# A change to a kernel

A Trainium2 kernel in raw Bass. Each change is traced through the code before it is run; then its result is given, and at the end why.

## The inputs

From the reference program:

~~~python
D_MODEL = 2048
BATCH = 1
SEQ = 256
DEPTH = 1
HEAD_DIM = 64
MOBA_HEADS = 16
MOBA_BLOCK = 256
MOBA_TOPK = 3
MOBA_Q_CHUNK = 128
SWA_Q_HEADS = 16
SWA_KV_HEADS = 4
SWA_WINDOW = 128
SWA_BLOCK = 128
N_GROUPS = 4
EXPERTS_PER_GROUP = 8
N_EXPERTS = N_GROUPS * EXPERTS_PER_GROUP
EXPERT_TOP_K = 2
D_EXPERT = D_MODEL // 4
MOE_BLOCK = 128
RMS_EPS = 1e-6
MOBA_W = MOBA_HEADS * HEAD_DIM
SWA_Q_W = SWA_Q_HEADS * HEAD_DIM
SWA_KV_W = SWA_KV_HEADS * HEAD_DIM
IN_SIZES = [MOBA_W, MOBA_W, MOBA_W, SWA_Q_W, SWA_KV_W, SWA_KV_W, D_MODEL, D_MODEL]
IN_COLS = sum(IN_SIZES)
kernel_name = "hybrid_moba_swa_sink_hiermoe_block"
_drawn_inputs = setup_inputs
def setup_inputs(seed: int = 0) -> dict:
    key = jax.random.key(seed)
    ks = jax.random.split(key, 20)
    L, D = DEPTH, D_MODEL
    f32 = jnp.float32
    nrm = lambda k, shape, fan_in: jax.random.normal(k, shape, f32) * fan_in ** -0.5
    gain = lambda k: 1.0 + 0.05 * jax.random.normal(k, (L, D), f32)
    return {
        "x": jax.random.normal(ks[0], (BATCH, SEQ, D), f32),
        "c": jax.random.normal(ks[1], (BATCH, D), f32),
        "w_ada": 0.5 * nrm(ks[2], (L, D, 6 * D), D),
        "b_ada": 0.02 * jax.random.normal(ks[3], (L, 6 * D), f32),
        "g_pre_mix": gain(ks[4]),
        "g_post_mix": gain(ks[5]),
        "w_in": nrm(ks[6], (L, D, IN_COLS), D),
        "swa_sinks": 0.5 * jax.random.normal(ks[7], (L, SWA_Q_HEADS), f32),
        "w_o_moba": nrm(ks[8], (L, MOBA_W, D), MOBA_W),
        "w_o_swa": nrm(ks[9], (L, SWA_Q_W, D), SWA_Q_W),
        "w_out": nrm(ks[10], (L, D, D), D),
        "g_pre_ffn": gain(ks[11]),
        "g_post_ffn": gain(ks[12]),
        "w_router_group": nrm(ks[13], (L, D, N_GROUPS), D),
        "b_router_group": 0.01 * jax.random.normal(ks[14], (L, N_GROUPS), f32),
        "w_router_expert": nrm(ks[15], (L, D, N_EXPERTS), D),
        "b_router_expert": 0.01 * jax.random.normal(ks[16], (L, N_EXPERTS), f32),
        "w_gate": nrm(ks[17], (L, N_EXPERTS, D, D_EXPERT), D),
        "w_up": nrm(ks[18], (L, N_EXPERTS, D, D_EXPERT), D),
        "w_down": nrm(ks[19], (L, N_EXPERTS, D_EXPERT, D), D_EXPERT),
    }
def setup_inputs(seed=0):
    import zlib
    import numpy as np
    out = dict(_drawn_inputs(seed))
    spreads = {}
    factors = {'g_post_ffn': 4.168}
    for name, (base, spread) in spreads.items():
        noise = np.random.default_rng([zlib.crc32(name.encode()), seed]).standard_normal(out[name].shape)
        drawn = base * np.exp(spread * noise) if base else spread * noise
        out[name] = __import__('jax').numpy.asarray(drawn.astype(out[name].dtype))
    for name, factor in factors.items():
        out[name] = (out[name] * factor).astype(out[name].dtype)
    return out
~~~

## The kernel

This version passes the check below. Parts that the changes do not touch are left out, as marked.

~~~python
import concourse.bass as bass
from concourse import mybir
F32 = mybir.dt.float32
F32R = mybir.dt.float32r
I32 = mybir.dt.int32
ALU = mybir.AluOpType
ACT = mybir.ActivationFunctionType
AX = mybir.AxisListType
P = 128
D = 2048
T = 256
TT = T // P
KB = D // P
NB = 512
DB = D // NB
# ... lines 16 to 20 left out
GROUPS, PER_GROUP = 4, 8
E = GROUPS * PER_GROUP
FE = 512
CAP = 64
# ... lines 25 to 33 left out
def decoder_block(nc, x, c, w_ada, b_ada, g_pre_mix, g_post_mix, w_in, swa_sinks, w_o_moba, w_o_swa, w_out,
                  g_pre_ffn, g_post_ffn, w_router_group, b_router_group, w_router_expert, b_router_expert,
                  w_gate, w_up, w_down, out):
    base = 16512
    def place(name, shape, dtype, at):
        return nc.alloc_sbuf_tensor_at(name, shape, dtype, offset=base + at)
    RING, V, XRES, SM = 0, 131072, 186368, 202752
    ring = place("ring", [P, 8, SLOT], F32, RING)
    xres = place("xres", [P, TT, D], F32, XRES)
    U0 = 65536
    hT_hi = place("hT_hi", [P, KB, T], F32R, U0)
    hT_lo = place("hT_lo", [P, KB, T], F32R, U0 + 16384)
    w_hi = place("w_hi", [P, SPLITS, NB], F32R, U0 + 32768)
    w_lo = place("w_lo", [P, SPLITS, NB], F32R, U0 + 40960)
    gates = place("gates", [P, TT, 2 * D], F32, U0 + 49152)
    gateA, gateB = gates[:, :, 0:D], gates[:, :, D:2 * D]
    xn = place("xn", [P, TT, KB, P], F32, U0 + 49152)
    qz = place("qz", [P, 2, 2, T], F32, XRES)
# ... lines 52 to 58 left out
    qk = place("qk", [P, 24, T], F32, V + 16384)
    vA = place("vA", [P, TT, HEADS * HD], F32, V + 40960)
    kB = place("kB", [P, KV, T], F32, V + 49152)
    vB = place("vB", [P, TT, KV * HD], F32, V + 53248)
    xnT = place("xnT", [P, KB, T], F32, V)
    yp = place("yp", [P, TT, KB, P], F32, V + 16384)
    y2 = place("y2", [P, TT, D], F32, V + 16384)
# ... lines 66 to 74 stand in the diff
    ye = place("ye", [P, D], F32, V + 40960)
    pick = place("pick", [P, TT, 2, CAP], F32, V + 49152)
    send = place("send", [P, T], F32, V + 50176)
    act = place("act", [P, 2, T], F32, V + 51200)
    actT = place("actT", [P, 2, 2, P], F32, V + 53248)
    mb = place("mb", [P, NB], F32, SM)
# ... lines 81 to 85 left out
    ident = place("ident", [P, P], F32, SM + 7680)
    msum_flat = place("msum", [P, 6 * KB], F32, SM + 8192)
    msum = msum_flat[:, :].rearrange("p (v k) -> p v k", k=KB)
    badac_flat = place("badac", [P, 6 * KB], F32, SM + 8576)
    badac = badac_flat[:, :].rearrange("p (v k) -> p v k", k=KB)
    gains_flat = place("gains", [P, 4 * KB], F32, SM + 8960)
    gains = gains_flat[:, :].rearrange("p (v k) -> p v k", k=KB)
# ... lines 93 to 98 stand in the diff
    nslope = place("nslope", [P, HEADS + 2], F32, SM + 9824)
    sink = place("sink", [P, HEADS], F32, SM + 9920)
    sel = place("sel", [P, 1], F32, SM + 10048)
    nsink = place("nsink", [P, HEADS], F32, SM + 9984)
    iota = place("iota", [P, T], F32, SM)
    wtok = place("wtok", [P, TT, 36], F32, SM + 1024)
    rank = place("rank", [P, TT, 34], F32, SM + 1312)
    wr = place("wr", [P, KB, 36], F32, SM + 1600)
    rbias = place("rbias", [P, 36], F32, SM + 3904)
    lg = place("lg", [P, TT, 36], F32, SM + 4064)
# ... lines 109 to 116 left out
    slot = place("slot", [P, 36], F32, SM + 5536)
    wsel = place("wsel", [P, 2], F32, SM + 5824)
    desc = place("desc", [P, E], F32, SM + 5696)
    upper = place("upper", [P, P], F32, SM + 6144)
    ones = place("ones", [P, P], F32, SM + 6656)
# ... lines 122 to 127 stand in the diff
    cmpj = place("cmpj", [P, 8, E], F32, V + 40960)
    eidf = place("eidf", [P, 8], F32, SM + 7552)
    bank = [nc.alloc_psum_tensor(f"bank{i}", [P, NB], F32) for i in range(8)]
    mod_rows = nc.dram_tensor("mod_rows", [4, D], F32, kind="Internal").ap()
    ada_v = w_ada[0].rearrange("(p h k) n -> p h k n", p=P, h=2)
# ... lines 133 to 142 left out
    def sem(name):
        return nc.alloc_semaphore(name)
    loaded = [sem(f"slot{s}_loaded") for s in range(8)]
    x_loaded, sink_loaded, rows_loaded, c_loaded, x_again = map(sem, (
        "x_loaded", "sink_loaded", "rows_loaded", "c_loaded", "x_again"))
    rows_T, cols_ready, vecs_T, vecs_rowed = map(sem, ("rows_T", "cols_ready", "vecs_T", "vecs_rowed"))
    c_sig, cond_ready, const_ready = map(sem, ("c_sig", "cond_ready", "const_ready"))
    ssq_done, inv_ready, rstd_ready = map(sem, ("ssq_done", "inv_ready", "rstd_ready"))
    xn_ready, xT_done, xT_evac = map(sem, ("xn_ready", "xT_done", "xT_evac"))
# ... lines 152 to 159 stand in the diff
        "pt_done", "pt_evac", "pv_done", "o_scaled", "ot_done", "ot_evac"))
# ... lines 161 to 168 stand in the diff
    acc_zero, picked, slots_done, slots_evac, got_done, got_evac = map(sem, (
        "acc_zero", "picked", "slots_done", "slots_evac", "got_done", "got_evac"))
    gu_half, sig_done, act_ready, aT_done, aT_evac = map(sem, (
        "gu_half", "sig_done", "act_ready", "aT_done", "aT_evac"))
    y_done, y_evac, send_ready, comb_done, comb_added = map(sem, (
        "y_done", "y_evac", "send_ready", "comb_done", "comb_added"))
    ov_go, ov_pick, ov_got, ov_in, ov_gu, ov_sig, ov_act, ov_aT, ov_aTe, ov_y, ov_ye, ov_comb = (
        sem(f"over_{n}") for n in ("go", "pick", "got", "in", "gu", "sig", "act", "aT", "aTe", "y", "ye", "comb"))
    acc_final, fin_ready, stored = sem("acc_final"), sem("fin_ready"), sem("stored")
# ... lines 178 to 180 left out
    C_GATES, C_O = 50, 82
    U_BLOCKS = 2 * KB
    U_GATES = U_BLOCKS + 7 * KB
    U_IN_END = U_GATES + 8 * KB
# ... lines 185 to 190 stand in the diff
        return ORDER[m % 8], m // 8 + 1
    def front(c):
        return c % 4, 16 * (c // 4 + 1)
    block = nc.Block()
    block.__enter__()
    @block.sync
    def _(sp):
# ... lines 198 to 202 left out
        def cols(v, hf, at):
            return v[:, hf, :, bass.ds(at, NB)]
        sp.dma_start(xres[:, :, :], x_v).then_inc(x_loaded, 16)
        for n in range(C_BLOCKS):
# ... lines 207 to 213 left out
            if part < 4:
                load(n % 4, cols(ada_v, part % 2, (part // 2) * D + q * NB))
            else:
                sp.dma_start(ring[:, n % 4, :].rearrange("p (k n) -> p k n", k=4),
                             in_q[:, q, :, COL_QA:COL_QA + 2 * NB]).then_inc(loaded[n % 4], 16)
        def in_block(n, col, sa, ada_to, split_to, last_split=True):
# ... lines 220 to 233 left out
        for b0, n, col in ((1, 1, COL_KA + NB), (2, 2, COL_QB), (4, 2, COL_VA)):
# ... lines 235 to 256 left out
        for n in range(16):
# ... lines 258 to 260 left out
            else:
                sp.wait_ge(split_ready, U_IN_END + 8 * (n - 3))
# ... lines 263 to 277 left out
        def expert_step(i, first):
            for m in range(24):
# ... lines 280 to 286 left out
                elif m < 6:
                    sp.wait_ge(split_used, U_END + CREDIT)
# ... lines 289 to 305 left out
        for t in range(TT):
            sp.wait_ge(fin_ready, t + 1)
            sp.dma_start(out_t[t], xres[:, t, :]).then_inc(stored, 16)
        sp.wait_ge(stored, 16 * TT)
    @block.gpsimd
    def _(pool):
# ... lines 312 to 332 left out
        pool.dma_start(sink[:, :], swa_sinks[0:1, :].broadcast_to([P, HEADS])).then_inc(sink_loaded, 16)
# ... lines 334 to 348 left out
        pool.dma_start(mod_rows.rearrange("v (k p) -> (v k) p", p=P), vrow[:, :]).then_inc(rows_stored, 16)
        pool.wait_ge(o_scaled, 17)
        pool.wait_ge(ot_evac, 17)
        pool.dma_start(xres[:, :, :], x_v).then_inc(x_again, 16)
        nc.gpsimd.iota(iota[:, :], pattern=[[1, T]], base=0, channel_multiplier=0,
# ... lines 354 to 358 left out
        nc.gpsimd.memset(ones[:, :], 1.0)
        nc.gpsimd.memset(upper[:, :], 1.0)
        pool.drain()
        for t in range(TT):
            nc.gpsimd.iota(wtok[:, t, 34:35], pattern=[[0, 1]], base=t * P, channel_multiplier=1,
                           allow_small_or_imprecise_dtypes=True)
# ... lines 365 to 373 stand in the diff
        for nb in range(DB):
            pool.wait_ge(gated, nb + 1)
            for t in range(TT):
                nc.gpsimd.tensor_tensor(
                    yp[:, t, nb * 4:(nb + 1) * 4, :],
                    gateA[:, t, nb * NB:(nb + 1) * NB].rearrange("p (k q) -> p k q", k=4),
                    gateB[:, t, nb * NB:(nb + 1) * NB].rearrange("p (k q) -> p k q", k=4), ALU.add)\
# ... lines 381 to 389 stand in the diff
    @block.scalar
    def _(sc_e):
        a = nc.scalar
        a_copy = lambda o, i_: a.activation(o, i_, ACT.Copy)
        def squares(n, src, buf):
            for t in range(TT):
                last = a.activation(buf, src[:, t, :], ACT.Square, accum_out=ssq[:, n, t:t + 1])
                sc_e.drain()
            last = sc_e.drain().then_inc(ssq_done, 1)
            sc_e.wait_ge(inv_ready, n + 1)
            a.activation(rstd[:, n, :], inv[:, n, :], ACT.Sqrt).then_inc(rstd_ready, 1)
# ... lines 401 to 408 left out
        squares(0, xres, gateA[:, 0, :])
        def ada_out(m):
            sc_e.wait_ge(ada_half, m * 2 + 2)
            sc_e.wait_ge(col_done, m + 1)
            a_copy(mb[:, :], bank[2][:, :]).then_inc(ada_evac, 1)
        def col_out(m, n):
            sc_e.wait_ge(col_done, m + 2)
            a_copy(msum_flat[:, bass.ds(n * 4, 4)], bank[2][:, 0:4]).then_inc(col_evac, 1)
        sc_e.sem_inc(col_evac, 1)
        for q in range(QUARTERS):
# ... lines 419 to 422 left out
            for k in range(4 * q, 4 * q + 4):
                if k % 4 == 0:
                    sc_e.wait_ge(xT_evac, 8)
                a.activation(xnT[:, k, :], xnT[:, k, :], ACT.Identity, bias=msum[:, 0, k:k + 1],
                             scale=colA[:, k:k + 1]).then_inc(xnT_mod, 1)
        def block_out(u_end, dst, banks=(0, 1), func=ACT.Copy):
            sc_e.wait_ge(split_used, u_end + CREDIT)
# ... lines 430 to 432 left out
        for n in range(2):
            block_out(U_BLOCKS, lambda t: qk[:, 4 * n + 2 * t:4 * n + 2 * t + 2, :].rearrange("p a t -> p (a t)"),
                      banks=((0, 1), (3, 4))[n])
# ... lines 436 to 447 left out
        sc_e.wait_ge(split_used, U_GATES + CREDIT)
# ... lines 449 to 452 left out
        a_copy(vB[:, :, :], bank[1][:, :].rearrange("p (t n) -> p t n", t=TT)).then_inc(block_evac, 1)
# ... lines 454 to 458 left out
        def exps(R, r, i):
# ... lines 460 to 462 left out
            for hh in range(2):
                for t, cut in ((0, t0), (1, t1)):
                    last = a.activation(sc[:, b, hh, cut], sc[:, b, hh, cut], ACT.Exp, scale=0.125,
                                        bias=nm[:, b, hh, t:t + 1], accum_out=den[:, b, hh, t:t + 1])
                if b == 1:
                    head = i * 4 + ((r // 2) * 2 + hh)
                    a.activation(esink[:, b, hh, :], nm[:, b, hh, :], ACT.Exp,
                                        bias=sink[:, bass.ds(head, 1)])
            sc_e.drain().then_inc(exped, 1)
        def pt_out(R, hh):
            sc_e.wait_ge(pt_done, R * 2 + (hh + 3))
            sc_e.wait_ge(pv_done, R * 2 + hh)
            a_copy(pT[:, hh, :], bank[5][:, 0:3 * P]).then_inc(pt_evac, 1)
        def ot_out(R, r, i):
            blk = i * 2 + (r // 2 + (0 if r % 2 == 0 else 16))
            sc_e.wait_ge(ot_done, R + 2)
            a_copy(qk[:, bass.ds(blk, 1), :].rearrange("p a t -> p (a t)"), bank[7][:, 0:T]).then_inc(ot_evac, 1)
        exps(0, 0, 0)
        with sc_e.Fori(0, 4) as i:
            for r in range(4):
# ... lines 483 to 491 left out
                if r % 2 == 1:
                    sc_e.wait_ge(split_used, i * 32 + (U_GATES + 16 * (r // 2 + 1) + CREDIT))
                    for t in range(TT):
                        last = a.activation(gates[:, t, bass.ds(i * 2 * NB + (r // 2) * NB, NB)], bank[t][:, :],
                                            ACT.Copy)
                    last.then_inc(block_evac, 1)
        sc_e.wait_ge(vecs_T, 1)
        a_copy(vrow[:, :], bank[2][0:4 * KB, 0:P]).then_inc(vecs_rowed, 1)
        sc_e.wait_ge(block_evac, 17)
        for nb in range(DB):
            for t in range(TT):
                cut = gates[:, t, :].rearrange("p (m n) -> p m n", m=2)[:, :, nb * NB:(nb + 1) * NB]
                last = a.activation(cut, cut, ACT.Sigmoid)
            last.then_inc(gate_ready, 1)
        for g in range(8):
            t, kq = g // 4, g % 4
            sc_e.wait_ge(yT_done, g + 1)
            a_copy(hT_hi[:, 4 * kq:4 * kq + 4, t * P:(t + 1) * P],
                   bank[g % 4][:, :].rearrange("p (k q) -> p k q", k=4)).then_inc(yT_hi, 1)
# ... lines 511 to 537 stand in the diff
                sc_e.wait_ge(aT_done, r + 1)
                a.activation(act[:, e, :], bank[e][:, 0:T], ACT.Sigmoid).then_inc(sig_done, 1)
            gather_out(r + 1)
            sc_e.wait_ge(aT_done, r + 2)
            a_copy(actT[:, :, :, :].rearrange("p e c s -> p (e c s)"), bank[2][:, :]).then_inc(aT_evac, 1)
            for nb in range(DB):
                sc_e.wait_ge(y_done, r * 4 + (nb + 1))
                sc_e.wait_ge(comb_done, r * 8 + (2 * nb + 2))
                a_copy(ye[:, nb * NB:(nb + 1) * NB], bank[3 + nb % 2][:, :]).then_inc(y_evac, 1)
        with sc_e.Fori(0, E // 4) as i:
            for x2 in range(2):
                pair(i * 2 + x2)
        sc_e.wait_ge(tables_ready, 2)
        n_over = sc_e.value_load(whole[0:1, 8:9], min_val=0, max_val=MAX_OVER)
        with sc_e.If(n_over > 0):
# ... lines 553 to 561 stand in the diff
                sc_e.wait_ge(ov_aT, j + 1)
                a_copy(actT[:, 0, :, :].rearrange("p c s -> p (c s)"), bank[2][:, 0:T]).then_inc(ov_aTe, 1)
                sc_e.wait_ge(ov_y, j + 1)
                for nb in range(DB):
                    last = a_copy(ye[0:CAP, nb * NB:(nb + 1) * NB], bank[3 + nb][0:CAP, :])
                last.then_inc(ov_ye, 1)
        sc_e.wait_ge(acc_final, 1)
        squares(3, acc, dump[:, :])
    @block.tensor
    def _(pe):
        mm, tr = nc.tensor.matmul, nc.tensor.transpose
        pe.sem_inc(split_used, CREDIT)
# ... lines 574 to 580 left out
        def ada(m, at):
            pe.wait_ge(col_evac, m + 1)
            for hf, (s, count) in enumerate(at):
                pe.wait_ge(loaded[s], count)
                for kk in range(8):
                    k = hf * 8 + kk
                    g = kk % 4
                    last = mm(bank[2][32 * g:32 * g + 32, :], condb[:, k, :], ring[:, s, kk * NB:(kk + 1) * NB],
                              start=(k < 4), stop=(k >= 12))
                last.then_inc(ada_half, 1)
        def col(m):
            pe.wait_ge(ada_evac, m + 1)
            for q in range(4):
                last = mm(bank[2][:, q:q + 1], mb[:, q * P:(q + 1) * P], sel[:, :], start=True, stop=True)
            last.then_inc(col_done, 1)
        def split_mm(o_of, hi, lo, k, b, start, stop):
            for t in range(TT):
                cut = slice(t * P, (t + 1) * P)
# ... lines 599 to 601 left out
            last.then_inc(split_used, 1)
        def split_mm_T(outs, k, b, start, stop):
            for blk in range(4):
                o = outs[blk // 2][:, (blk % 2) * T:(blk % 2 + 1) * T]
                cut = slice(blk * P, (blk + 1) * P)
# ... lines 607 to 610 left out
            last.then_inc(split_used, 1)
# ... lines 612 to 614 left out
        tr(bank[7][:, P:P + 4 * KB], grow[:, :], ident[0:4 * KB, 0:4 * KB]).then_inc(rows_T, 1)
        pe.wait_ge(cond_ready, 1)
        for q in range(QUARTERS):
            for part in range(2):
                ada(2 * q + part, [front(5 * q + 2 * part), front(5 * q + 2 * part + 1)])
                if q == 0 and part == 0:
                    for g in range(8):
                        t, kq = g // 4, g % 4
# ... lines 623 to 654 left out
        for k in range(KB):
# ... lines 656 to 659 left out
            for blk in range(2):
                o = bank[0][:, blk * T:(blk + 1) * T]
                cut = slice(blk * P, (blk + 1) * P)
# ... lines 663 to 665 left out
            for t in range(TT):
                o = bank[1][:, t * T:(t + 1) * T]
                cut = slice(t * P, (t + 1) * P)
# ... lines 669 to 671 left out
            last.then_inc(split_used, 1)
# ... lines 673 to 675 left out
        def scores(R, r, i):
# ... lines 677 to 679 left out
            for hh in range(2):
                o = bank[SB[hh]]
                q0, q1 = qz[:, b, hh, 0:P], qz[:, b, hh, P:T]
                if b == 0:
                    kk = i * 2 + (8 + r // 2)
# ... lines 685 to 724 left out
        with pe.Fori(0, 4) as i:
            for half in range(2):
# ... lines 727 to 731 left out
                for w in range(2):
# ... lines 733 to 742 left out
                    if w == 0:
                        col(m)
# ... lines 745 to 747 left out
        pe.wait_ge(vecs_ready, 1)
        pe.wait_ge(col_evac, ADA_BLOCKS + 1)
        tr(bank[2][0:4 * KB, 0:P], vecs[:, :, :].rearrange("p v k -> p (v k)"), ident[:, :]).then_inc(vecs_T, 1)
# ... lines 751 to 753 left out
        for nb in range(DB):
            if nb >= 2:
                pe.wait_ge(gated, nb - 1)
            for m in range(2):
                pe.wait_ge(oT_split, m + 1)
                outs = bank[4 * (nb % 2) + 2 * m:4 * (nb % 2) + 2 * m + 2]
                for kk in range(8):
                    pe.wait_ge(split_ready, U_IN_END + nb * 16 + m * 8 + kk + 1)
                    b = kk % SPLITS
                    split_mm(lambda t: outs[t][:, :], hT_hi, hT_lo, m * 8 + kk, b, kk == 0, kk == 7)
        pe.wait_ge(y_added, DB * TT)
        pe.wait_ge(gated, DB)
        for g in range(8):
            t, kq = g // 4, g % 4
            if g >= 4:
                pe.wait_ge(yT_ready, g - 3)
            for q in range(4):
                last = tr(bank[g % 4][:, q * P:(q + 1) * P], yp[:, t, 4 * kq + q, :], ident[:, :])
# ... lines 772 to 798 stand in the diff
        pe.wait_ge(rconst_ready, 1)
        mm(bank[5][:, 0:E], upper[:, :], em[:, 0, :], start=True, stop=True)
        mm(bank[5][:, E:2 * E], ones[:, :], em[:, 0, :], start=True, stop=False)
        mm(bank[5][:, E:2 * E], upper[:, :], em[:, 1, :], start=False, stop=True)
        mm(bank[5][:, 2 * E:3 * E], ones[:, :], em[:, 0, :], start=True, stop=False)
        mm(bank[5][:, 2 * E:3 * E], ones[:, :], em[:, 1, :], start=False, stop=True).then_inc(rank_done, 1)
        def gather(r1, first=False):
            pe.wait_ge(picked, r1 + 1)
            if not first:
                pe.wait_ge(got_evac, r1 * 4)
            for t in range(TT):
                last = mm(bank[7][:, 0:36], pick[:, t, :, :].rearrange("p e s -> p (e s)"), wtok[:, t, :],
# ... lines 811 to 823 stand in the diff
        gather(0, first=True)
        def uses(s, i3, more):
            return i3 * 48 + 16 * (FRONT_USES[s] + more)
        def gate_up(slots, o, got):
            for hf in range(2):
# ... lines 829 to 832 left out
                for kk in range(8):
                    k = hf * 8 + kk
                    for g in range(2):
                        last = mm(o[CAP * g:CAP * g + CAP, :].rearrange("p (m n) -> p m n", m=2), got(k),
                                  both[:, :, kk, g * T:(g + 1) * T], start=(k == 0), stop=(k == KB - 1))
                yield last
        def pair(r, i, x2):
            for e in range(2):
                pe.wait_ge(act_ready, r * 2 + (e + 1))
                if e == 0:
                    pe.wait_ge(got_evac, r * 4 + 4)
                sl = [(e_chunk(12 * x2 + 4 * e + q)[0],
                       uses(e_chunk(12 * x2 + 4 * e + q)[0], i, e_chunk(12 * x2 + 4 * e + q)[1])) for q in range(4)]
                for last in gate_up(sl, bank[e], lambda k: xeT[:, k, CAP * e:CAP * e + CAP]):
                    last.then_inc(gu_half, 1)
            gather(r + 1)
            for e in range(2):
# ... lines 850 to 852 left out
                for cb in range(2):
                    last = tr(bank[2][:, (2 * e + cb) * P:(2 * e + cb + 1) * P], act[:, e, cb * P:(cb + 1) * P],
# ... lines 855 to 889 left out
        with pe.If(n_over > 0):
            pe.wait_ge(got_evac, 4 * (E // 2 + 1))
            with pe.Fori(0, n_over) as j:
# ... lines 893 to 895 left out
                for k in range(KB):
                    for t in range(TT):
                        last = mm(bank[5 + k // 8][:, (k % 8) * CAP:(k % 8 + 1) * CAP], h[:, t, k, :],
# ... lines 899 to 903 left out
                for last in gate_up(sl, bank[0], lambda k: xeT[:, k, 0:CAP]):
# ... lines 905 to 907 left out
                for cb in range(2):
                    last = tr(bank[2][:, cb * P:(cb + 1) * P], act[:, 0, cb * P:(cb + 1) * P], ident[:, :])
# ... lines 910 to 913 left out
                for nb in range(DB):
                    for g in range(2):
                        for cb in range(2):
                            last = mm(bank[3 + nb][0:CAP, :], actT[:, 0, cb, CAP * g:CAP * g + CAP],
                                      ring[:, ORDER[4 + g], cb * D + nb * NB:cb * D + (nb + 1) * NB],
# ... lines 919 to 921 left out
                for nb in range(DB):
                    for t in range(TT):
                        last = mm(bank[2 * nb + t][:, :], send[0:CAP, t * P:(t + 1) * P],
                                  ye[0:CAP, nb * NB:(nb + 1) * NB], start=True, stop=True)
                last.then_inc(ov_comb, 1)
# ... lines 927 to 934 stand in the diff
            dve.wait_ge(rstd_ready, n + 1)
        dve.sem_inc(biased, 1)
        dve.sem_inc(o_scaled, 1)
        dve.sem_inc(act_ready, 2)
        dve.sem_inc(comb_added, 2)
        dve.wait_ge(const_ready, 1)
        v.tensor_reduce(sel[:, :], ident[:, 0:97:32], AX.X, ALU.add)
        dve.wait_ge(c_sig, 1)
        v.tensor_tensor(cc[:, 2, :], cc[:, 0, :], cc[:, 1, :], ALU.mult)
        dve.drain()
        v.tensor_copy(condb[:, :, :], cc[:, 2, :].unsqueeze(2).broadcast_to([P, KB, 32])).then_inc(cond_ready, 1)
# ... lines 946 to 952 stand in the diff
        for g in range(8):
            t, kq = g // 4, g % 4
            dve.wait_ge(xT_done, g + 1)
            v.tensor_copy(xnT[:, 4 * kq:4 * kq + 4, t * P:(t + 1) * P],
                          bank[5 + g % 2][:, :].rearrange("p (k q) -> p k q", k=4)).then_inc(xT_evac, 1)
        def split_steps(s, count, u, k0=0, k1=8):
            if k0 == 0:
                dve.wait_ge(loaded[s], count)
            hi_of = lambda k: w_hi[:, k % SPLITS, :]
            for k in range(k0, k1 + 1):
                if k < k1:
                    dve.wait_ge(split_used, u + (k + 1))
                    v.tensor_copy(hi_of(k), ring[:, s, k * NB:(k + 1) * NB]).then_inc(hi_done, 1)
                if k > k0:
                    dve.wait_ge(hi_done, u + k)
                    v.tensor_tensor(w_lo[:, (k - 1) % SPLITS, :], ring[:, s, (k - 1) * NB:k * NB],
                                    hi_of(k - 1).bitcast(F32), ALU.subtract).then_inc(split_ready, 1)
        for q in range(QUARTERS):
            cut = slice(4 * q, 4 * q + 4)
            dve.wait_ge(col_evac, 2 * q + 3)
            v.tensor_tensor(msum[:, 0:2, cut], msum[:, 0:2, cut], badac[:, 0:2, cut], ALU.add)
            dve.drain()
            v.scalar_tensor_tensor(colA[:, cut], msum[:, 1, cut], 1.0, gains[:, 0, cut], ALU.add, ALU.mult)\
                .then_inc(colA_ready, 1)
            dve.wait_ge(xnT_mod, 4 * (q + 1))
            v.tensor_copy(hT_hi[:, cut, :], xnT[:, cut, :])
            dve.drain()
            v.tensor_tensor(hT_lo[:, cut, :], xnT[:, cut, :], hT_hi[:, cut, :].bitcast(F32), ALU.subtract)\
                .then_inc(hT_ready, 1)
            split_steps(*front(5 * q + 4), 8 * q)
# ... lines 983 to 992 left out
        def bias_max(R, r, i):
# ... lines 994 to 1007 left out
            if b == 0:
                v.tensor_scalar(nm[:, b, :, :], mx[:, b, :, :], -0.125, None, ALU.mult).then_inc(nm_ready, 1)
# ... lines 1010 to 1042 left out
        for n, m, g in ((0, 2, 1), (3, 5, 3)):
            v.tensor_tensor(vecs[:, n, :], msum[:, m, :], gains[:, g, :], ALU.mult)
        v.tensor_copy(vecs[:, 1, :], msum[:, 3, :])
        v.scalar_tensor_tensor(vecs[:, 2, :], msum[:, 4, :], 1.0, gains[:, 2, :], ALU.add, ALU.mult)
        dve.drain().then_inc(vecs_ready, 1)
        dve.wait_ge(ot_evac, 17)
        dve.wait_ge(split_used, U_IN_END + CREDIT)
        for m in range(2):
            src = qk[:, 16 * m:16 * m + 8, :]
            cut = slice(8 * m, 8 * m + 8)
            v.tensor_copy(hT_hi[:, cut, :], src)
            dve.drain()
            v.tensor_tensor(hT_lo[:, cut, :], src, hT_hi[:, cut, :].bitcast(F32), ALU.subtract).then_inc(oT_split, 1)
        def gate_out(nb):
            dve.wait_ge(gate_ready, nb + 1)
            dve.wait_ge(split_used, U_IN_END + 16 * (nb + 1) + CREDIT)
            for m, gt in ((0, gateA), (1, gateB)):
                for t in range(TT):
                    cut = gt[:, t, nb * NB:(nb + 1) * NB]
                    last = v.tensor_tensor(cut, cut, bank[4 * (nb % 2) + 2 * m + t][:, :], ALU.mult)
            last.then_inc(gated, 1)
        for n in range(8):
            split_steps(*front(C_O + n), U_IN_END + 8 * n, 0, 4)
            if n % 2 == 0 and n > 0:
                gate_out(n // 2 - 1)
            split_steps(*front(C_O + n), U_IN_END + 8 * n, 4, 8)
        gate_out(DB - 1)
        for g in range(8):
            t, kq = g // 4, g % 4
            dve.wait_ge(yT_hi, g + 1)
# ... lines 1073 to 1096 stand in the diff
            v.tensor_tensor(tmp, vals, wide(top, n), ALU.is_equal)
            dve.drain()
            v.tensor_tensor(tmp, tmp, order.unsqueeze(1).broadcast_to([P, TT, n]), ALU.mult)
            dve.drain()
            v.tensor_reduce(m3[:, 3, :], tmp, AX.X, ALU.max)
            dve.drain()
            v.tensor_tensor(hot, tmp, wide(m3[:, 3, :], n), ALU.is_equal)
# ... lines 1104 to 1111 stand in the diff
        v.tensor_tensor(ex[:, :, 0:GROUPS], lg[:, :, 0:GROUPS], wide(m3[:, 0, :], GROUPS), ALU.subtract)
        first_of(goh[:, :, :], lg[:, :, 0:GROUPS], m3[:, 0, :], desc[:, 0:GROUPS], tg[:, :, :], GROUPS)
        v.tensor_scalar(tg[:, :, :], goh[:, :, :], -1.0, 1e30, ALU.add, ALU.mult)
        dve.drain()
        for t in range(TT):
            v.tensor_tensor(em[:, t, :].rearrange("p (g e) -> p g e", g=GROUPS),
                            lg[:, t, GROUPS:36].rearrange("p (g e) -> p g e", g=GROUPS),
                            tg[:, t, :].unsqueeze(2).broadcast_to([P, GROUPS, PER_GROUP]), ALU.add)
        dve.drain()
        v.tensor_reduce(m3[:, 1, :], em[:, :, :], AX.X, ALU.max)
        dve.drain()
        first_of(oh1[:, :, :], em[:, :, :], m3[:, 1, :], desc[:, :], te[:, :, :], E)
        v.scalar_tensor_tensor(em[:, :, :], oh1[:, :, :], -3e30, em[:, :, :], ALU.mult, ALU.add)
        dve.drain()
        v.tensor_reduce(m3[:, 2, :], em[:, :, :], AX.X, ALU.max)
# ... lines 1127 to 1130 left out
        v.tensor_tensor(em[:, :, :], oh1[:, :, :], oh2[:, :, :], ALU.add)
        dve.drain().then_inc(hot_ready, 1)
        dve.wait_ge(ex_done, 1)
        v.tensor_reduce(m3[:, 0, :], ex[:, :, 0:GROUPS], AX.X, ALU.add)
        dve.drain()
        v.scalar_tensor_tensor(m3[:, 0, :], ex[:, :, 4], 1.0, m3[:, 0, :], ALU.add, ALU.mult)
# ... lines 1137 to 1139 left out
        v.tensor_tensor(m3[:, 2, :], m3[:, 1, :], ex[:, :, 4], ALU.mult)
        v.tensor_tensor(oh1[:, :, :], oh1[:, :, :], wide(m3[:, 1, :], E), ALU.mult)
# ... lines 1142 to 1151 left out
        def pick_pair(r1, first=False):
            if not first:
                dve.wait_ge(got_done, r1 * 4)
# ... lines 1155 to 1160 left out
        pick_pair(0, first=True)
# ... lines 1162 to 1189 left out
        def pair(r):
# ... lines 1191 to 1199 left out
            for e in range(2):
# ... lines 1201 to 1203 left out
                v.tensor_tensor(act[:, e, :], act[:, e, :], bank[e][:, T:2 * T], ALU.mult).then_inc(act_ready, 1)
            for nb in range(DB):
                for t in range(TT):
                    dve.wait_ge(comb_done, r * 8 + (nb * 2 + t + 9))
                    cut = acc[:, t, nb * NB:(nb + 1) * NB]
                    v.tensor_tensor(cut, cut, bank[5 + t][:, :], ALU.add).then_inc(comb_added, 1)
# ... lines 1210 to 1216 left out
        with dve.If(n_over > 0):
            dve.wait_ge(got_done, 4 * (E // 2 + 1))
            with dve.Fori(0, n_over) as j:
                v.tensor_scalar(te[:, :, :], over[:, :, :], -0.5, None, ALU.is_gt)
                v.tensor_scalar(oh1[:, :, :], over[:, :, :], CAP - 0.5, None, ALU.is_lt)
                dve.drain()
                v.tensor_tensor(te[:, :, :], te[:, :, :], oh1[:, :, :], ALU.mult)
                dve.drain()
                v.scalar_tensor_tensor(oh1[:, :, :], over[:, :, :], 1.0, te[:, :, :], ALU.add, ALU.mult)
                v.tensor_tensor(oh2[:, :, :], wtok[:, :, 0:E], te[:, :, :], ALU.mult)
                dve.drain()
                v.tensor_reduce(rover[:, :], oh1[:, :, :], AX.X, ALU.add)
                v.tensor_reduce(tover[:, :, 0], oh2[:, :, :], AX.X, ALU.add)
                v.tensor_copy(tover[:, :, 1], wtok[:, :, 34])
                v.tensor_scalar(over[:, :, :], over[:, :, :], -float(CAP), None, ALU.add)
                dve.drain()
                v.tensor_scalar(rover[:, :], rover[:, :], -1.0, None, ALU.add)
                dve.drain()
                for t in range(TT):
                    last = v.tensor_scalar(pick[:, t, 0, :], iota[:, 0:CAP], rover[:, t:t + 1], None, ALU.is_equal)
                last.then_inc(ov_pick, 1)
                dve.wait_ge(ov_in, j + 1)
                v.tensor_scalar(send[0:CAP, :], iota[0:CAP, :], slot[0:CAP, 1:2], slot[0:CAP, 0:1],
                                ALU.is_equal, ALU.mult)
                dve.wait_ge(ov_sig, j + 1)
                v.tensor_tensor(act[:, 0, :], act[:, 0, :], bank[0][:, 0:T], ALU.mult)
                dve.drain()
                v.tensor_tensor(act[:, 0, :], act[:, 0, :], bank[0][:, T:2 * T], ALU.mult).then_inc(ov_act, 1)
                dve.wait_ge(ov_comb, j + 1)
                for nb in range(DB):
                    for t in range(TT):
                        cut = acc[:, t, nb * NB:(nb + 1) * NB]
# ... lines 1249 to 1255 stand in the diff
            dve.drain()
            v.tensor_tensor(xres[:, t, :], xres[:, t, :], acc[:, t, :], ALU.add).then_inc(fin_ready, 1)
    block.__exit__(None, None, None)
_INS = ["x", "c", "w_ada", "b_ada", "g_pre_mix", "g_post_mix", "w_in", "swa_sinks", "w_o_moba", "w_o_swa", "w_out",
        "g_pre_ffn", "g_post_ffn", "w_router_group", "b_router_group", "w_router_expert", "b_router_expert",
        "w_gate", "w_up", "w_down"]
def kernel(**inputs):
# ... lines 1263 to 1272 left out
    out = nc.dram_tensor("out_0", (1, T, D), F32, kind="ExternalOutput").ap()
# ... lines 1274 to 1276 left out
~~~

## The check

Each version is built for the chip and then run in the instruction-level simulator with its race detector on. The run must end, and the outputs must be finite and agree with the reference within bounds. A version can fail by a data race, a semaphore race, a deadlock, NaN or inf, wrong values, a read of memory that it has not written, or a refusal by the build. The simulator fills memory that was never written with NaN and refuses most reads of bytes that still belong to an earlier tile.

## Change 1, to the kernel above

~~~diff
--- before.py
+++ after.py
@@ -66,9 +66,8 @@
     h = place("h", [P, TT, KB, P], F32, V + 16384)
     acc = place("acc", [P, TT, D], F32, V)
     rowGm = place("rowGm", [P, D], F32, V)
-    rowAf = place("rowAf", [P, D], F32, V + 8192)
-    rowSf = place("rowSf", [P, D], F32, V + 32768)
-    h2T = place("h2T", [P, KB, T], F32, V + 32768)
+    dump_y = place("dump_y", [P, D], F32, V + 8192)
+    x2T = place("x2T", [P, KB, T], F32, V + 32768)
     dump = place("dump", [P, D], F32, V + 40960)
     xeT = place("xeT", [P, KB, P], F32, V + 32768)
     rowGf = place("rowGf", [P, D], F32, V + 32768)
@@ -93,6 +92,9 @@
     vecs = place("vecs", [P, 4, KB], F32, SM + 9216)
     colA = place("colA", [P, KB], F32, SM + 9472)
     cc = place("cc", [P, 3, KB], F32, SM + 9536)
+    gainF = place("gainF", [P, KB], F32, SM + 9472)
+    shiftF = place("shiftF", [P, KB], F32, SM + 9536)
+    ssq_part = place("ssq_part", [P, TT, DB], F32, SM + 5856)
     ssq = place("ssq", [P, 4, TT], F32, SM + 9728)
     inv = place("inv", [P, 4, TT], F32, SM + 9760)
     rstd = place("rstd", [P, 4, TT], F32, SM + 9792)
@@ -122,6 +124,8 @@
     over = place("over", [P, TT, E], F32, SM + 7168)
     tover = place("tover", [P, TT, 2], F32, SM + 7424)
     rover = place("rover", [P, TT], F32, SM + 7456)
+    swr = place("swr", [P, KB, 36], F32, V + 40960)
+    swp = place("swp", [P, 36], F32, SM + 4064)
     cnt = place("cnt", [P, E], F32, SM + 4064)
     cum = place("cum", [P, E], F32, SM + 4192)
     whole = place("whole", [P, 16], I32, SM + 7488)
@@ -152,8 +156,8 @@
     ada_half, ada_evac, col_done, col_evac = map(sem, ("ada_half", "ada_evac", "col_done", "col_evac"))
     colA_ready, xnT_mod, hT_ready = map(sem, ("colA_ready", "xnT_mod", "hT_ready"))
     hi_done, split_ready, split_used, block_evac = map(sem, ("hi_done", "split_ready", "split_used", "block_evac"))
-    vecs_ready, rows_stored, rowm_loaded, rowf_loaded = map(sem, (
-        "vecs_ready", "rows_stored", "rowm_loaded", "rowf_loaded"))
+    vecs_ready, rows_stored, rowm_loaded, colf_loaded, rowf_loaded = map(sem, (
+        "vecs_ready", "rows_stored", "rowm_loaded", "colf_loaded", "rowf_loaded"))
     qz_zero, qz_ready, scored, biased, nm_ready, exped = map(sem, (
         "qz_zero", "qz_ready", "scored", "biased", "nm_ready", "exped"))
     pt_done, pt_evac, pv_done, o_scaled, ot_done, ot_evac = map(sem, (
@@ -161,8 +165,10 @@
     gate_ready = sem("gate_ready")
     oT_split, gated, y_added, yT_done, yT_hi, yT_ready = map(sem, (
         "oT_split", "gated", "y_added", "yT_done", "yT_hi", "yT_ready"))
-    y2_evac, x2_ready, h_ready, h2T_done, h2T_evac = map(sem, (
-        "y2_evac", "x2_ready", "h_ready", "h2T_done", "h2T_evac"))
+    y2_squared, y2_evac, x2_ready, h_ready, x2T_done, x2T_evac = map(sem, (
+        "y2_squared", "y2_evac", "x2_ready", "h_ready", "x2T_done", "x2T_evac"))
+    x2T_evac1 = sem("x2T_evac1")
+    shift_in, shift_done = map(sem, ("shift_in", "shift_done"))
     router_loaded, rconst_ready, logits_done, ex_in, ex_done, hot_ready, rank_done, tables_ready = map(sem, (
         "router_loaded", "rconst_ready", "logits_done", "ex_in", "ex_done", "hot_ready", "rank_done",
         "tables_ready"))
@@ -185,6 +191,7 @@
     U_O_END = U_IN_END + 2 * DB * 8
     U_END = U_O_END + DB * KB
     CREDIT = SPLITS
+    FIRST_GATHER = (0, 1, 3, 4)
     def slot4(s):
         return ring[:, s, :].rearrange("p (k n) -> p k n", k=8)
     def e_chunk(m):
@@ -365,9 +372,9 @@
         nc.gpsimd.affine_select(out=upper[:, :], in_=upper[:, :], compare_op=ALU.is_gt, fill=0.0, base=0,
                                 pattern=[[1, P]], channel_multiplier=-1)
         pool.drain().then_inc(rconst_ready, 1)
-        pool.dma_start(wr[:, :, 0:GROUPS], w_router_group[0].rearrange("(p k) n -> p k n", k=KB))\
+        pool.dma_start(wr[:, :, 0:GROUPS], w_router_group[0].rearrange("(k p) n -> p k n", p=P))\
             .then_inc(router_loaded, 16)
-        pool.dma_start(wr[:, :, GROUPS:36], w_router_expert[0].rearrange("(p k) n -> p k n", k=KB))\
+        pool.dma_start(wr[:, :, GROUPS:36], w_router_expert[0].rearrange("(k p) n -> p k n", p=P))\
             .then_inc(router_loaded, 16)
         pool.dma_start(rbias[:, 0:GROUPS], b_router_group[0:1, :].broadcast_to([P, GROUPS])).then_inc(router_loaded, 16)
         pool.dma_start(rbias[:, GROUPS:36], b_router_expert[0:1, :].broadcast_to([P, E])).then_inc(router_loaded, 16)
@@ -381,9 +388,11 @@
                     .then_inc(y_added, 1)
         pool.wait_ge(y_added, DB * TT)
         pool.wait_ge(rows_stored, 16)
-        for n, row in ((0, rowGm), (2, rowAf), (1, rowSf)):
-            pool.dma_start(row[:, :], mod_rows[n:n + 1, :].broadcast_to([P, D])).then_inc(rowm_loaded, 16)
-        pool.wait_ge(h_ready, TT)
+        pool.dma_start(rowGm[:, :], mod_rows[0:1, :].broadcast_to([P, D])).then_inc(rowm_loaded, 16)
+        for n, col in ((2, gainF), (1, shiftF)):
+            pool.dma_start(col[:, :], mod_rows[n].rearrange("(p k) -> p k", k=KB)).then_inc(colf_loaded, 16)
+        pool.wait_ge(y2_evac, DB)
+        pool.wait_ge(ssq_done, 2)
         nc.gpsimd.memset(acc[:, :, :], 0.0).then_inc(acc_zero, 1)
         pool.wait_ge(acc_final, 1)
         pool.dma_start(rowGf[:, :], mod_rows[3:4, :].broadcast_to([P, D])).then_inc(rowf_loaded, 16)
@@ -511,27 +520,40 @@
         for nb in range(DB):
             sc_e.wait_ge(split_used, U_O_END + 16 * (nb + 1) + CREDIT)
             for t in range(TT):
-                last = a_copy(y2[:, t, nb * NB:(nb + 1) * NB], bank[4 + 2 * (nb % 2) + t][:, :])
-            last.then_inc(y2_evac, 1)
-        sc_e.wait_ge(y2_evac, DB)
-        squares(1, y2, dump[:, :])
-        sc_e.wait_ge(x2_ready, 1)
-        squares(2, xres, dump[:, :])
-        for g in range(8):
-            t, kq = g // 4, g % 4
-            sc_e.wait_ge(h2T_done, g + 1)
-            a_copy(h2T[:, 4 * kq:4 * kq + 4, t * P:(t + 1) * P],
-                   bank[g % 4][:, :].rearrange("p (k q) -> p k q", k=4)).then_inc(h2T_evac, 1)
+                a.activation(dump_y[:, 0:NB], bank[4 + 2 * (nb % 2) + t][:, :], ACT.Square,
+                             accum_out=ssq_part[:, t, nb:nb + 1])
+                sc_e.drain().then_inc(y2_squared, 1)
+        sc_e.wait_ge(inv_ready, 2)
+        a.activation(rstd[:, 1, :], inv[:, 1, :], ACT.Sqrt).then_inc(rstd_ready, 1)
+        for g in range(DB):
+            sc_e.wait_ge(x2T_done, g + 1)
+            a_copy(x2T[:, 4 * g:4 * g + 4, 0:P], bank[g][:, :].rearrange("p (k q) -> p k q", k=4))\
+                .then_inc(x2T_evac, 1)
+        for t in range(TT):
+            sc_e.wait_ge(x2_ready, DB * (t + 1))
+            a.activation(dump_y[:, :], xres[:, t, :], ACT.Square, accum_out=ssq[:, 2, t:t + 1])
+            sc_e.drain()
+        sc_e.drain().then_inc(ssq_done, 1)
+        sc_e.wait_ge(inv_ready, 3)
+        a.activation(rstd[:, 2, :], inv[:, 2, :], ACT.Sqrt).then_inc(rstd_ready, 1)
+        sc_e.drain()
+        for t in range(TT):
+            a.activation(h[:, t, :, :], xres[:, t, :].rearrange("p (q k) -> p k q", k=KB), ACT.Copy,
+                         scale=rstd[:, 2, t:t + 1]).then_inc(h_ready, 1)
         sc_e.wait_ge(ex_in, 1)
         a.activation(ex[:, :, :], ex[:, :, :], ACT.Exp).then_inc(ex_done, 1)
-        def gather_out(r1):
+        def gather_out(r1, banks=(7, 7, 7, 7)):
             sc_e.wait_ge(slots_done, r1 + 1)
             a_copy(slot[:, :], bank[7][:, 0:36]).then_inc(slots_evac, 1)
             for g in range(4):
                 sc_e.wait_ge(got_done, r1 * 4 + (g + 1))
-                a_copy(xeT[:, 4 * g:4 * g + 4, :], bank[7][:, :].rearrange("p (k s) -> p k s", k=4))\
-                    .then_inc(got_evac, 1)
-        gather_out(0)
+                for kk in range(4):
+                    k = 4 * g + kk
+                    last = a.activation(xeT[:, k, :], bank[banks[g]][:, kk * P:(kk + 1) * P], ACT.Identity,
+                                        bias=shiftF[:, k:k + 1], scale=gainF[:, k:k + 1])
+                last.then_inc(got_evac, 1)
+        sc_e.wait_ge(colf_loaded, 32)
+        gather_out(0, FIRST_GATHER)
         def pair(r):
             for e in range(2):
                 sc_e.wait_ge(gu_half, r * 4 + 2 * (e + 1))
@@ -553,9 +575,9 @@
             with sc_e.Fori(0, n_over) as j:
                 sc_e.wait_ge(ov_got, j + 1)
                 a_copy(slot[0:CAP, 0:2], bank[7][0:CAP, 0:2])
-                for n in range(2):
-                    last = a_copy(xeT[:, 8 * n:8 * n + 8, 0:CAP],
-                                  bank[5 + n][:, :].rearrange("p (k s) -> p k s", k=8))
+                for k in range(KB):
+                    last = a.activation(xeT[:, k, 0:CAP], bank[5 + k // 8][:, (k % 8) * CAP:(k % 8 + 1) * CAP],
+                                        ACT.Identity, bias=shiftF[:, k:k + 1], scale=gainF[:, k:k + 1])
                 last.then_inc(ov_in, 1)
                 sc_e.wait_ge(ov_gu, j + 1)
                 a.activation(act[:, 0, :], bank[0][:, 0:T], ACT.Sigmoid).then_inc(ov_sig, 1)
@@ -772,27 +794,31 @@
             last.then_inc(yT_done, 1)
         pe.wait_ge(yT_ready, 8)
         for nb in range(DB):
+            if nb == 2:
+                pe.wait_ge(shift_in, 1)
+                pe.wait_ge(rconst_ready, 1)
+                mm(bank[0][:, 0:36], ones[:, :], swp[:, :], start=True, stop=True).then_inc(shift_done, 1)
             if nb >= 2:
                 pe.wait_ge(y2_evac, nb - 1)
             for k in range(KB):
                 pe.wait_ge(split_ready, U_O_END + nb * 16 + k + 1)
                 split_mm(lambda t: bank[4 + 2 * (nb % 2) + t][:, :], hT_hi, hT_lo, k, k % SPLITS, k == 0,
                          k == KB - 1)
+        pe.wait_ge(shift_in, 2)
         for g in range(8):
             t, kq = g // 4, g % 4
-            if g == 0:
-                pe.wait_ge(h_ready, TT)
-            if g >= 4:
-                pe.wait_ge(h2T_evac, g - 3)
+            pe.wait_ge(x2_ready, g + 1)
             for q in range(4):
-                last = tr(bank[g % 4][:, q * P:(q + 1) * P], h[:, t, 4 * kq + q, :], ident[:, :])
-            last.then_inc(h2T_done, 1)
-        pe.wait_ge(h2T_evac, 8)
-        pe.wait_ge(router_loaded, 64)
-        pe.wait_ge(y2_evac, DB)
+                k = 4 * kq + q
+                last = tr(bank[g][:, q * P:(q + 1) * P], xres[:, t, k * P:(k + 1) * P], ident[:, :])
+            last.then_inc(x2T_done, 1)
         for t in range(TT):
             for k in range(KB):
-                last = mm(bank[4][:, t * 64:t * 64 + 36], h2T[:, k, t * P:(t + 1) * P], wr[:, k, :],
+                if t == 0 and k % 4 == 0:
+                    pe.wait_ge(x2T_evac, k // 4 + 1)
+                if t == 1 and k % 4 == 0:
+                    pe.wait_ge(x2T_evac1, k // 4 + 1)
+                last = mm(bank[t][:, 0:36], x2T[:, k, t * P:(t + 1) * P], wr[:, k, :],
                           start=(k == 0), stop=(k == KB - 1))
         last.then_inc(logits_done, 1)
         pe.wait_ge(hot_ready, 1)
@@ -811,13 +837,16 @@
                           start=(t == 0), stop=(t == TT - 1))
             last.then_inc(slots_done, 1)
             for g in range(4):
-                if g == 0:
+                if first:
+                    pe.wait_ge(h_ready, TT)
+                elif g == 0:
                     pe.wait_ge(slots_evac, r1 + 1)
                 else:
                     pe.wait_ge(got_evac, r1 * 4 + g)
+                o = bank[FIRST_GATHER[g] if first else 7]
                 for kk in range(4):
                     for t in range(TT):
-                        last = mm(bank[7][:, kk * P:(kk + 1) * P], h[:, t, 4 * g + kk, :],
+                        last = mm(o[:, kk * P:(kk + 1) * P], h[:, t, 4 * g + kk, :],
                                   pick[:, t, :, :].rearrange("p e s -> p (e s)"), start=(t == 0), stop=(t == TT - 1))
                 last.then_inc(got_done, 1)
         pe.wait_ge(tables_ready, 1)
@@ -927,8 +956,8 @@
     @block.vector
     def _(dve):
         v = nc.vector
-        def inverse(n):
-            dve.wait_ge(ssq_done, n + 1)
+        def inverse(n, squared):
+            dve.wait_ge(ssq_done, squared)
             v.tensor_scalar(inv[:, n, :], ssq[:, n, :], 1.0 / D, EPS, ALU.mult, ALU.add)
             dve.drain()
             v.reciprocal(inv[:, n, :], inv[:, n, :]).then_inc(inv_ready, 1)
@@ -946,7 +975,7 @@
         dve.wait_ge(rows_T, 1)
         v.tensor_copy(badac_flat[:, :], bank[7][:, 0:6 * KB])
         v.tensor_copy(gains_flat[:, :], bank[7][:, P:P + 4 * KB])
-        inverse(0)
+        inverse(0, 1)
         for t in range(TT):
             v.tensor_scalar(xn[:, t, :, :], xres[:, t, :].rearrange("p (k q) -> p k q", k=KB),
                             rstd[:, 0, t:t + 1], None, ALU.mult).then_inc(xn_ready, 1)
@@ -1073,24 +1102,47 @@
             cut = (slice(None), slice(4 * kq, 4 * kq + 4), slice(t * P, (t + 1) * P))
             v.tensor_tensor(hT_lo[cut], bank[g % 4][:, :].rearrange("p (k q) -> p k q", k=4),
                             hT_hi[cut].bitcast(F32), ALU.subtract).then_inc(yT_ready, 1)
+        def router_weights():
+            dve.wait_ge(router_loaded, 64)
+            col = lambda n: vecs[:, n, :].unsqueeze(2).broadcast_to([P, KB, 36])
+            v.tensor_tensor(swr[:, :, :], wr[:, :, :], col(1), ALU.mult)
+            dve.drain()
+            v.tensor_reduce(swp[:, :], swr[:, :, :].rearrange("p k n -> p n k"), AX.X, ALU.add).then_inc(shift_in, 1)
+            v.tensor_tensor(wr[:, :, :], wr[:, :, :], col(2), ALU.mult)
+        def y_out(nb):
+            for t in range(TT):
+                dve.wait_ge(y2_squared, 2 * nb + t + 1)
+                cut = slice(nb * NB, (nb + 1) * NB)
+                last = v.tensor_tensor(y2[:, t, cut], bank[4 + 2 * (nb % 2) + t][:, :], rowGm[:, cut], ALU.mult)
+            last.then_inc(y2_evac, 1)
         for n in range(8, 16):
-            split_steps(*front(C_O + n), U_IN_END + 8 * n)
-        dve.wait_ge(rowm_loaded, 48)
+            split_steps(*front(C_O + n), U_IN_END + 8 * n, 0, 4)
+            if n == 8:
+                dve.wait_ge(rconst_ready, 1)
+                router_weights()
+            elif n == 10:
+                dve.wait_ge(rowm_loaded, 16)
+            if n % 2 == 0 and n > 8:
+                y_out(n // 2 - 5)
+            if n == 14:
+                dve.wait_ge(shift_done, 1)
+                v.tensor_tensor(rbias[:, :], rbias[:, :], bank[0][:, 0:36], ALU.add).then_inc(shift_in, 1)
+            split_steps(*front(C_O + n), U_IN_END + 8 * n, 4, 8)
+        y_out(DB - 1)
         dve.wait_ge(x_again, 16)
-        inverse(1)
+        v.tensor_reduce(ssq[:, 1, :], ssq_part[:, :, :], AX.X, ALU.add)
+        dve.drain()
+        inverse(1, 1)
         for t in range(TT):
-            v.scalar_tensor_tensor(y2[:, t, :], y2[:, t, :], rstd[:, 1, t:t + 1], rowGm[:, :], ALU.mult, ALU.mult)
-        dve.drain()
-        v.tensor_tensor(xres[:, :, :], xres[:, :, :], y2[:, :, :], ALU.add)
-        dve.drain().then_inc(x2_ready, 1)
-        by_block = lambda ap: ap.rearrange("p (q k) -> p k q", k=KB)
-        inverse(2)
-        for t in range(TT):
-            v.scalar_tensor_tensor(h[:, t, :, :], by_block(xres[:, t, :]), rstd[:, 2, t:t + 1],
-                                   by_block(rowAf[:, :]), ALU.mult, ALU.mult)
-        dve.drain()
-        for t in range(TT):
-            v.tensor_tensor(h[:, t, :, :], h[:, t, :, :], by_block(rowSf[:, :]), ALU.add).then_inc(h_ready, 1)
+            for nb in range(DB):
+                cut = slice(nb * NB, (nb + 1) * NB)
+                v.scalar_tensor_tensor(xres[:, t, cut], y2[:, t, cut], rstd[:, 1, t:t + 1], xres[:, t, cut],
+                                       ALU.mult, ALU.add).then_inc(x2_ready, 1)
+        for g in range(DB):
+            dve.wait_ge(x2T_done, DB + g + 1)
+            v.tensor_copy(x2T[:, 4 * g:4 * g + 4, P:T], bank[DB + g][:, :].rearrange("p (k q) -> p k q", k=4))\
+                .then_inc(x2T_evac1, 1)
+        inverse(2, 2)
         def wide(ap, n):
             return ap.unsqueeze(2).broadcast_to([P, TT, n])
         def first_of(hot, vals, top, order, tmp, n):
@@ -1104,8 +1156,9 @@
             dve.drain()
         dve.wait_ge(rconst_ready, 1)
         dve.wait_ge(logits_done, 1)
-        v.tensor_tensor(lg[:, :, :], bank[4][:, 0:P].rearrange("p (t n) -> p t n", t=TT)[:, :, 0:36],
-                        rbias[:, :].unsqueeze(1).broadcast_to([P, TT, 36]), ALU.add)
+        for t in range(TT):
+            v.scalar_tensor_tensor(lg[:, t, :], bank[t][:, 0:36], rstd[:, 2, t:t + 1], rbias[:, :], ALU.mult,
+                                   ALU.add)
         dve.drain()
         v.tensor_reduce(m3[:, 0, :], lg[:, :, 0:GROUPS], AX.X, ALU.max)
         dve.drain()
@@ -1249,7 +1302,7 @@
                         last = v.tensor_tensor(cut, cut, bank[2 * nb + t][:, :], ALU.add)
                 last.then_inc(ov_go, 1)
         dve.drain().then_inc(acc_final, 1)
-        inverse(3)
+        inverse(3, 3)
         dve.wait_ge(rowf_loaded, 16)
         for t in range(TT):
             v.scalar_tensor_tensor(acc[:, t, :], acc[:, t, :], rstd[:, 3, t:t + 1], rowGf[:, :], ALU.mult, ALU.mult)
~~~

### Trace

1. Hunks in order.
- Buffers: `rowAf`, `rowSf`, `h2T` go; `dump_y` (V+8192, 8192 B) and `x2T` (V+32768, 16384 B) come.
- `gainF`, `shiftF` lie over `colA`, `cc`; `ssq_part` is at SM+5856 (32 B); `swr` at V+40960 (2304 B); `swp` at SM+4064 (144 B).
- Semaphores: `colf_loaded`, `y2_squared`, `x2T_done`, `x2T_evac`, `x2T_evac1`, `shift_in`, `shift_done`. `FIRST_GATHER` = banks 0, 1, 3, 4.
- Pool: `wr` is loaded as (k p); one row and two column DMAs replace three rows; the `acc` memset has new waits.
- Scalar: squares taken from PSUM, `x2T` copies, `h` written here, gain and shift applied in both gathers.
- PE: a shift matmul in bank 0, transposes of `xres` into banks 0 to 7, logits in banks 0 and 1, new first-gather banks.
- Vector: `inverse` takes a count; `router_weights`, `y_out`, residual by blocks, `x2T` second half, logits scaled by rstd.

2. Is the algebra right? The row store uses `"v (k p) -> (v k) p"`, so `vecs[p,n,k]` is element k·128+p. The new `wr` has that layout, and so has `x2T`, from `xres[:, t, k * P:(k + 1) * P]`. Vector 1 is the shift, vector 2 is (1+scale)·gain. The logit becomes rstd·Σ x·gain·w + (bias + Σ shift·w), which is the old product expanded. `swp` sums over k; the `ones` matmul sums partitions and broadcasts the result.

3. Does the gather agree? `h[:, t, k, q]` takes `xres` element q·16+k. The gathered output has q on partitions, and `gainF[q,k]` is element q·16+k of `mod_rows[2]`, through `"(p k) -> p k"`. An unused slot now holds the shift instead of 0. The printed overflow `send` multiplies by the slot weight; with no picked token that weight is a sum of zeros. Values agree there; the ordinary pair's `send` is left out.

4. Can the o-projection loop lock? By Vector: n=8 does splits 0..3, router weights, then 4..7. n=10 does 0..3, then `y_out(0)`, needing `y2_squared` 1 and 2. Scalar gives these after `split_used` U_O_END+16+CREDIT, which is PE finishing nb=0 from n=8,9, already split. n=12 calls `y_out(1)`, n=14 `y_out(2)`, and the tail `y_out(3)`. PE at nb=2 wants `y2_evac` 1 (given at n=10), at nb=3 wants 2 (given at n=12). `y_out(2)` needs nb=2 finished, whose n=12,13 splits are complete. With 4 split buffers and CREDIT 4, n=10's first four need only n=9 consumed, and nb=1 has no evacuation wait. No cycle.

5. The shift exchange: PE before nb=2 waits `shift_in` 1 (given at n=8) and `rconst_ready`. Vector waits `shift_done` at n=14, after `y_out(2)` has already required PE past that matmul. Bank 0 was last read for `hT_lo`; `pe.wait_ge(yT_ready, 8)` stands earlier. The second `shift_in` follows the bias read of bank 0, and PE waits for 2 before transposing into it.

6. Banks 4 to 7: Scalar squares bank b, drains, increments; Vector reads b only then, while Scalar is on the other t's bank. PE overwrites at nb=2 after `y2_evac` 1, which follows both reads. No two engines meet in a bank.

7. Transposes: PE waits `x2_ready` g+1; increment t·4+nb+1 covers exactly `xres` block (t, nb). g=0 uses bank 0, g=4 bank 4, g=7 bank 7. All of `y_out` precedes `x2_ready` 1 on Vector, so banks 4 to 7 are drained. Logits t=0 begin in bank 0 after `x2T_evac` 1, that bank's evacuation; t=1 writes bank 1 after evacuation 4 was seen. Second halves wait `x2T_evac1` 1..4. Separate semaphores for Scalar and Vector leave no mixed increments.

8. Norm counts: `ssq_done` is now 1 (first), 2 (residual), 3 (final), matching `inverse(1, 1)`, `inverse(2, 2)`, `inverse(3, 3)`. `inv_ready` and `rstd_ready` still reach 2, 3, 4, and `squares(3, ...)` waits `inv_ready` 4. `ssq_part` has eight drained writes, and `y_out(3)` waited for `y2_squared` 8 before the reduce; a drain follows the reduce. The Vector page warns of stale same-engine reads: Sqrt into `rstd` is followed by `sc_e.drain()` before `h`, and each `ssq` write is drained too.

9. Can the `acc` memset hit live bytes? It covers `rowGm` and `dump_y`. `y2_evac` 4 ends the `rowGm` reads; `ssq_done` 2 ends the `dump_y` writes. `gates` t=1 also reaches into V..V+16384; PE passed `y_added` before the o-projection, so Scalar's first `dump_y` write comes after the last gate read.

10. Other overlays. `h` covers `y2`; Scalar starts `h` after `x2_ready` 8, the last `y2` read. `y2` covers `yp`; Vector waited `yT_hi` 8, after every transpose. `swr` is consumed before `shift_in` 1, and `x2T` is written after `shift_in` 2. `xeT` covers `x2T`; the first gather follows `picked`, after `logits_done`. `lg` covers `swp`, which PE read before `shift_done`.

11. Does `swp` or `ssq_part` meet `vrow`? Its place is left out. `desc` (its write is not printed) and `upper` at SM+6144 box in 5856, since a 512 B `vrow` starting near there would run into `upper`, written by Pool before `rows_stored` is awaited. For SM+4064..4208, `rbias` ends at 4048, which bounds only one side. At n=8 Vector waits `rconst_ready` and `router_loaded`. A clash would need an unseen placement that puts `vrow` there; no printed line shows it.

12. First gather: banks 0 and 1 were read into `lg` before `hot_ready`; 3 and 4 were evacuated. The slot matmul stays in bank 7, so dropping the `slots_evac` wait is harmless. PE waits `h_ready` 2. Pair 0 awaits `got_evac` 4 before writing banks 0 and 1. Scalar waits `colf_loaded` 32, the full total of two DMAs, before `gainF` or `shiftF` is read, and the DMAs follow `rows_stored`.

13. Operands: Identity with [P,1] scale and bias already appears for `xnT`. Copy with a pointer scale is new in print; the ScalarE tables page allows per-partition scale for any table but notes special Copy operand handling. The `lg` op has a single PSUM input. The removed `router_loaded` wait on PE is carried by `shift_in` 2, since Vector awaited 64.

14. No printed line fails. The riskiest new access is `acc` zeroed over `dump_y`, closed by `pool.wait_ge(ssq_done, 2)`. What remains open is the unseen place of `vrow` against `swp`, and the builder's view of Copy with a scale operand. The forecast is that the version passes.

Verdict before the run: it passes the check (chance of passing: 79 in 100).

### Result

The version passed the check.

## Why change 1 passed

A near version failed with a data race:

~~~text
PsumBankConflict: PSUM bank conflict (core 0): DVE READ(bank4) and the earlier Activation READ(bank4) both use PSUM bank 4, partitions 0-31, and nothing orders them: the earlier instruction is Activation instruction #261 and engine DVE is only synchronized with Activation instructions through #260.
Prior Instruction I-1250 : ACT Activation wait:S[split_used]>=356 out=[dt.float32@dump_y_75_set:[[2048, 128], [1, 512]], dt.float32@ssq_part_100_set:[[8, 128], [1, 1]]] in=[dt.float32@bank4_set:[[512, 128], [1, 512]], 0, 1, 0] func=ActivationFunctionType.Square 
[cut]
~~~

From that version to this one:

~~~diff
--- before.py
+++ after.py
@@ -523,6 +523,5 @@
                 a.activation(dump_y[:, 0:NB], bank[4 + 2 * (nb % 2) + t][:, :], ACT.Square,
                              accum_out=ssq_part[:, t, nb:nb + 1])
-                sc_e.drain()
-            sc_e.drain().then_inc(y2_squared, 1)
+                sc_e.drain().then_inc(y2_squared, 1)
         sc_e.wait_ge(inv_ready, 2)
         a.activation(rstd[:, 1, :], inv[:, 1, :], ACT.Sqrt).then_inc(rstd_ready, 1)
@@ -802,5 +801,4 @@
             if nb >= 2:
                 pe.wait_ge(y2_evac, nb - 1)
-                pe.wait_ge(y2_squared, nb - 1)
             for k in range(KB):
                 pe.wait_ge(split_ready, U_O_END + nb * 16 + k + 1)
@@ -1113,6 +1111,6 @@
             v.tensor_tensor(wr[:, :, :], wr[:, :, :], col(2), ALU.mult)
         def y_out(nb):
-            dve.wait_ge(split_used, U_O_END + 16 * (nb + 1) + CREDIT)
             for t in range(TT):
+                dve.wait_ge(y2_squared, 2 * nb + t + 1)
                 cut = slice(nb * NB, (nb + 1) * NB)
                 last = v.tensor_tensor(y2[:, t, cut], bank[4 + 2 * (nb % 2) + t][:, :], rowGm[:, cut], ALU.mult)
@@ -1133,5 +1131,4 @@
         y_out(DB - 1)
         dve.wait_ge(x_again, 16)
-        dve.wait_ge(y2_squared, DB)
         v.tensor_reduce(ssq[:, 1, :], ssq_part[:, :, :], AX.X, ALU.add)
         dve.drain()
~~~

The easiest place to break is the PSUM accumulator that two engines now read: Scalar squares `bank[4 + 2 * (nb % 2) + t]`, and Vector multiplies the same bank by `rowGm` in `y_out`. In the near version both followed PE only. Scalar waited `split_used`, and `y_out` waited `U_O_END + 16 * (nb + 1) + CREDIT` on it; for nb=0 that is 336 + 16 + 4 = 356, the value printed on the Activation.

The message puts that Square's read of bank 4 beside a DVE read with nothing ordering them. The DVE instruction is cut, so it is likely `y_out(0)` at t=0. The rule comes from the message and the PSUM page: ScalarE and VectorE may not use one bank and quadrant at once, even when both only read.

Here each Square is followed by `sc_e.drain().then_inc(y2_squared, 1)`, and Vector waits `dve.wait_ge(y2_squared, 2 * nb + t + 1)`: 1 for bank 4, 2 for bank 5, and 8 for the last.

The dropped waits are implied. PE's `y2_evac` wait follows Vector reads that themselves followed the squares, and `y_out(3)` has waited for 8 before `ssq_part` is reduced. The simulator passed this version; a chip run is not run.

The trace in hindsight. Step 6 decided it by giving the order square, drain, increment, Vector read; step 14 ranked the `acc` memset as riskier, but the near version broke at step 6's place.

Step 6 is false in "while Scalar is on the other t's bank": when Vector reads t=1 (bank 5 at nb=0), Scalar has finished bank 4 and its next bank is 6. The conclusion stands.

Step 10 is false in "`xeT` covers `x2T`": `xeT` is 16·128·4 = 8192 B, the first half of the 16384 B `x2T`.

Step 11 rested on the left-out place of `vrow`, and part of step 3 on the left-out ordinary `send`. The pass shows no clash or wrong value there in the simulator. It also settles step 13's doubt: the builder accepted Copy with a pointer scale.

To carry over. When a change makes ScalarE and VectorE both read one PSUM accumulator, check for a wait between the two readers for each bank; a wait of each on the matmul does not order them, and reads against reads collide too.
